# A change to a kernel

A Trainium2 kernel in Tile for eight cores. Each change is traced through the code before it is run; then its result is given, and at the end why.

## The inputs

From the reference program:

~~~python
D_MODEL = 1024
BATCH = 1
SEQ = 2048
DEPTH = 1
G_GROUPS = 8
G_WIDTH = 512
G_HEAD = G_WIDTH // G_GROUPS
CHUNK = 128
R_WIDTH = 512
R_HEAD = 64
R_HEADS = R_WIDTH // R_HEAD
DECAY_LORA = 32
AAA_LORA = 32
GATE_LORA = 96
D_FF = 4 * D_MODEL
ALPHA = (2.0 * DEPTH) ** 0.25
BETA = (8.0 * DEPTH) ** -0.25
LN_EPS = 1e-5
GN_EPS = 64e-5
R_SHIFT_COLS = 3 * R_WIDTH + DECAY_LORA + AAA_LORA + GATE_LORA
IN_COLS = 2 * G_WIDTH + R_SHIFT_COLS + 2 * D_MODEL
kernel_name = 'hybrid_gmlp_rwkv7_deepnorm_adaln'
_first_inputs = setup_float32
~~~

The reference program's inputs, by name, type and shape, before any split over the cores:

~~~text
x: bfloat16 [1, 2048, 1024]
c: bfloat16 [1, 1024]
w_ada: bfloat16 [1, 1024, 6144]
b_ada: bfloat16 [1, 6144]
w_in: bfloat16 [1, 1024, 4768]
b_in: bfloat16 [1, 4768]
g_ln_v: bfloat16 [1, 512]
b_ln_v: bfloat16 [1, 512]
w_spatial: bfloat16 [1, 8, 128, 128]
b_spatial: bfloat16 [1, 8, 128]
mu_shift: bfloat16 [1, 1696]
w0: bfloat16 [1, 512]
w_decay_up: bfloat16 [1, 32, 512]
a0: bfloat16 [1, 512]
w_aaa_up: bfloat16 [1, 32, 512]
w_gate_up: bfloat16 [1, 96, 512]
k_k: bfloat16 [1, 512]
k_a: bfloat16 [1, 512]
r_k: bfloat16 [1, 8, 64]
gn_gain: bfloat16 [1, 512]
gn_bias: bfloat16 [1, 512]
w_branch_a: bfloat16 [1, 512, 1024]
w_branch_b: bfloat16 [1, 512, 1024]
w_out: bfloat16 [1, 1024, 1024]
b_out: bfloat16 [1, 1024]
ln1_g: bfloat16 [1, 1024]
ln1_b: bfloat16 [1, 1024]
w_ff1: bfloat16 [1, 1024, 4096]
b_ff1: bfloat16 [1, 4096]
w_ff2: bfloat16 [1, 4096, 1024]
b_ff2: bfloat16 [1, 1024]
ln2_g: bfloat16 [1, 1024]
ln2_b: bfloat16 [1, 1024]
~~~

## The kernel

This version passes the check below. Parts that the changes do not touch are left out, as marked.

~~~python
import numpy as np
import concourse.bass as bass
import concourse.tile as tile
from concourse import mybir
BF = mybir.dt.bfloat16
F32 = mybir.dt.float32
I32 = mybir.dt.int32
ALU = mybir.AluOpType
AF = mybir.ActivationFunctionType
AX = mybir.AxisListType
P = 128
D = 1024
TOK = 256
HALO = TOK + 1
KD = D // P
ALPHA = 2.0 ** 0.25
LN_EPS = 1e-5
GN_EPS = 64e-5
EM05 = float(np.exp(-0.5))
LAM = 40
GROUPS = [list(range(8))]
C_ID, C_MU, C_MD, C_MO, C_BLK, C_CEN, C_HS, C_N = 0, 128, 384, 512, 640, 768, 896, 1408
def input_shard_spec():
    return {}
# ... lines 25 to 28 left out
    row, col = i[:, None], i[None, :]
    blk16 = (row // 16) == (col // 16)
    blk64 = (row // 64) == (col // 64)
    big = float(2 ** LAM)
# ... lines 33 to 42 left out
def kernel(tc, ins, outs):
    nc = tc.nc
    PE, ACT, DVE, POOL, SP = nc.tensor, nc.scalar, nc.vector, nc.gpsimd, nc.sync
    out = outs[0]
    W = {k: v for k, v in ins.items()}
    from contextlib import ExitStack
    with ExitStack() as st:
        cpool = st.enter_context(tc.sbuf_pool(name="consts", bufs=1))
# ... lines 51 to 55 left out
        psum = st.enter_context(tc.psum_pool(name="psum", bufs=1))
        def mmps(shape=(P, 512), dt=F32, name="mm"):
            return psum.tile(list(shape), dt, name=name, tag="mm", bufs=2)
        def chps(shape=(P, 512), dt=F32, name="ch"):
            return psum.tile(list(shape), dt, name=name, tag="ch", bufs=4)
        def mk_alloc(pool):
            def alloc(shape, dt, name, tag=None, bufs=None):
                kw = {}
                if tag:
                    kw["tag"] = tag
                if bufs:
                    kw["bufs"] = bufs
                return pool.tile(list(shape), dt, name=name, **kw)
            return alloc
        A, B, C = mk_alloc(apool), mk_alloc(s1pool), mk_alloc(s2pool)
        pid_sp = SP.partition_id()
        pid_v = DVE.partition_id()
        onef = cpool.tile([P, 8], F32, name="onef")
        DVE.memset(onef[:], 1.0)
        ones = cpool.tile([1, P], BF, name="ones")
        DVE.memset(ones[:], 1.0)
        c_sb = cpool.tile([8, P], BF, name="c_sb")
        ACT.dma_start(out=c_sb[:], in_=W["c"].rearrange("o (k p) -> (o k) p", p=P))
        warm = cpool.tile([1, 8], F32, name="warm")
        ACT.activation(warm[:], onef[0:1, :], AF.Tanh)
        id8 = cpool.tile([8, 8], BF, name="id8")
# ... lines 82 to 88 left out
        bada1 = cpool.tile([1, 256], BF, name="bada1")
        SP.dma_start(out=bada1[:], in_=W["b_ada"][:, bass.ds(pid_sp * 256, 256)])
        x_sb = apool.tile([P, 2, D], BF, name="x_sb")
# ... lines 92 to 100 left out
        con = cpool.tile([P, C_N], BF, name="con")
        table = nc.inline_tensor(_constants(), name="ctable")
        ACT.dma_start(out=con[:], in_=table[:, :])
        ident = con[:, C_ID:C_ID + 128]
        prows = [cpool.tile([P, P], BF, name=f"prow{i}") for i in range(2)]
# ... lines 106 to 109 left out
        def prm(eng, g, name, ap, n, width=P):
            pidx[name] = g * P + nrow[g]
            eng.dma_start(out=prows[g][nrow[g]:nrow[g] + n, 0:width], in_=ap)
            nrow[g] += n
        def rows(ap):
            return ap.rearrange("o (n p) -> (o n) p", p=P)
# ... lines 116 to 126 left out
        wlora = cpool.tile([P, KD, 160], BF, name="wlora")
        win = W["w_in"].rearrange("o (k p) n -> p (o k) n", p=P)
        SP.dma_start(out=wlora[:], in_=win[:, :, 2560:2720])
        wup = cpool.tile([64, 512], BF, name="wup")
# ... lines 131 to 137 left out
        wgu = cpool.tile([96, 512], BF, name="wgu")
        wlist = []
        def wcols(ap, c0):
            return ap[:, :, c0:c0 + 512]
# ... lines 142 to 154 left out
        NBUF = 6
        def load_next():
            i = len(wt)
            if i >= len(wlist):
                return
            src = wlist[i]
            t = wpool.tile([P, src.shape[1], src.shape[2]], BF, name=f"w{i}", tag="w", bufs=NBUF)
            SP.dma_start(out=t[:], in_=src)
            wt.append(t)
        for _ in range(NBUF):
            load_next()
        neghalf = cpool.tile([P, 2], F32, name="neghalf")
        DVE.memset(neghalf[:], -0.5)
        lamb = cpool.tile([P, 1], F32, name="lamb")
        DVE.memset(lamb[:], -LAM * float(np.log(2.0)))
        flags = cpool.tile([P, 8], F32, name="flags")
        DVE.memset(flags[:], 1.0)
        DVE.memset(flags[:, 0:1], 0.0)
        flag = cpool.tile([P, 1], F32, name="flag")
# ... lines 174 to 176 left out
        cth = cpool.tile([P, 8], F32, name="cth")
        ACT.activation(cth[:], cps[:], AF.Tanh, scale=0.5)
        cat = cpool.tile([P, 8], F32, name="cat")
        DVE.scalar_tensor_tensor(cat[:], cth[:], 1.0, cps[:], ALU.add, ALU.mult)
        cact = cpool.tile([P, 8], BF, name="cact")
# ... lines 182 to 185 left out
        mrow = cpool.tile([1, 256], BF, name="mrow")
# ... lines 187 to 193 left out
        hx = cpool.tile([P, KD], F32, name="hx")
# ... lines 195 to 207 left out
        sh1 = cpool.tile([P, KD], F32, name="sh1")
        DVE.tensor_copy(sh1[:], mcp[:, 0:8])
        sc1 = cpool.tile([P, KD], F32, name="sc1")
        DVE.tensor_scalar(sc1[:], mcp[:, 8:16], 1.0, None, ALU.add)
        pc = cpool.tile([P, 2, P], F32, name="pc")
        def prm_cols(g):
            pps = mmps((P, P), BF, f"pps{g}")
            PE.transpose(pps[:], prows[g][:], ident)
            DVE.tensor_copy(pc[:, g, :], pps[:])
        prm_cols(0)
        def cols(name, n, i=0, rows_=slice(0, P)):
            j = pidx[name] + i
            return pc[rows_, j // P, j % P:j % P + n]
        def col(name, i=0, rows_=slice(0, P)):
            return cols(name, 1, i, rows_)
        ommu = cpool.tile([P, 14], F32, name="ommu")
        nfix = cpool.tile([P, 14], F32, name="nfix")
        nfl = cpool.tile([P, 1], F32, name="nfl")
# ... lines 226 to 230 left out
        w0h = cpool.tile([P, 4], F32, name="w0h")
        DVE.tensor_scalar(w0h[:], cols("w0", 4), 0.5, None, ALU.mult)
        a0h = cpool.tile([P, 4], F32, name="a0h")
        DVE.tensor_scalar(a0h[:], cols("a0", 4), 0.5, None, ALU.mult)
        kah = cpool.tile([P, 4], F32, name="kah")
        DVE.tensor_scalar(kah[:], cols("k_a", 4), 0.5, None, ALU.mult)
        kam = cpool.tile([P, 4], F32, name="kam")
        DVE.tensor_scalar(kam[:], cols("k_a", 4), -0.5, 1.0, ALU.mult, ALU.add)
        hT = apool.tile([P, KD, HALO + 1], BF, name="hT")
        hh = cpool.tile([P, KD], F32, name="hh")
# ... lines 241 to 248 left out
        zk = C([P, 4, TOK], BF, "zk", tag="d4", bufs=2)
        zr = A([P, 4, TOK], BF, "zr", tag="zr")
        zv = A([P, 4, TOK], BF, "zv", tag="zv")
        zl = B([P, TOK], F32, "zl", tag="zl")
        zx = B([64, TOK], BF, "zx", tag="zx")
        zg = A([96, TOK], F32, "zg", tag="zg")
        def shifted(lhs, m, pj, wj, dst):
            ps = chps((P, HALO), F32, "zps")
            for k in range(KD):
                PE.matmul(ps[0:m, :], lhs(k), hT[:, k, 0:HALO], start=(k == 0), stop=(k == KD - 1))
            t1 = B([P, TOK], F32, "t1", tag="t1", bufs=3)
            rr = slice(0, m)
            ACT.activation(
                t1[rr, :], ps[rr, 0:TOK], AF.Identity, bias=pc[rr, 0, pj:pj + 1], scale=pc[rr, 0, wj:wj + 1]
            )
            oj = (pj - pidx["b_rkv"]) if pj < pidx["b_rkv"] + 12 else 12 + pj - pidx["b_l1"]
            POOL.tensor_tensor(t1[rr, 0:1], t1[rr, 0:1], nfix[rr, oj:oj + 1], ALU.add)
            DVE.scalar_tensor_tensor(
                dst, ps[rr, 1:HALO], ommu[rr, oj:oj + 1], t1[rr, :], ALU.mult, ALU.add
            )
# ... lines 269 to 279 left out
        f8 = B([P, 2, 1040], F32, "f8", tag="f8")
        thd = f8[:, 0, 0:1024].rearrange("p (t s) -> p t s", t=4)
        tha = C([P, 4, TOK], BF, "tha", tag="OR", bufs=4)
# ... lines 283 to 298 left out
        cs = f8[:, 0, :].rearrange("p (a b) -> p a b", a=8)
# ... lines 300 to 307 left out
        E2 = C([P, 8, 130], BF, "E2", tag="d2", bufs=2)
        ACT.activation(E2[:], cm[:], AF.Exp, bias=lamb[:], scale=-1.0)
        E0 = C([P, 8, 130], BF, "E0", tag="d2", bufs=2)
        ACT.activation(E0[:], cs[:], AF.Exp)
        eL = B([P, 8], BF, "eL", tag="eL")
        DVE.tensor_scalar(eL[:], E1[:, :, 129:130].squeeze(2), float(2 ** LAM), None, ALU.mult)
        kks = C([P, 4, TOK], BF, "kks", tag="BG", bufs=3)
        for t in range(4):
            DVE.tensor_scalar(kks[:, t, :], zk[:, t, :], col("k_k", t), None, ALU.mult)
        sq = C([P, 4, TOK], BF, "sq", tag="KG", bufs=3)
        ACT.activation(sq[:], kks[:], AF.Square)
        ssp = mmps((P, 16), F32, "ssp")
        for c in range(2):
            for t in range(4):
# ... lines 322 to 324 left out
                )
        def rsqrt(src, n, op, val, scale, name):
            x = B([P, n], F32, name + "x", tag="rqx")
            if op == "max":
                DVE.tensor_scalar(x[:], src, val, None, ALU.max)
            else:
                DVE.tensor_scalar(x[:], src, scale, val, ALU.mult, ALU.add)
            xm = B([P, n], F32, name + "m", tag="rqm")
            DVE.tensor_scalar(xm[:], x[:], -0.5, None, ALU.mult)
            s = B([P, n], I32, name + "s", tag="rqs")
            DVE.tensor_scalar(s[:], x[:].bitcast(I32), 1, None, ALU.arith_shift_right)
            y = B([P, n], I32, name + "y", tag="rqy")
            DVE.tensor_scalar(y[:], s[:], -1.0, float(0x5F3759DF), ALU.mult, ALU.add)
            cur = y[:].bitcast(F32)
            for it in range(2):
                q = B([P, n], F32, f"{name}q{it}", tag=f"rqq{it}")
                DVE.tensor_tensor(q[:], cur, cur, ALU.mult)
                q2 = B([P, n], F32, f"{name}r{it}", tag=f"rqr{it}")
                DVE.tensor_tensor(q2[:], q[:], xm[:], ALU.mult)
                y2 = B([P, n], F32, f"{name}z{it}", tag=f"rqz{it}")
                DVE.scalar_tensor_tensor(y2[:], q2[:], 1.5, cur, ALU.add, ALU.mult)
                cur = y2[:]
            return cur
# ... lines 348 to 356 left out
        for tt in range(2):
# ... lines 358 to 361 left out
            DVE.tensor_tensor(kkn[:, 2 * tt:2 * tt + 2, :], ps[:], kks[:, 2 * tt:2 * tt + 2, :], ALU.mult)
        nb = C([P, 4, TOK], BF, "nb", tag="OR", bufs=4)
        t2 = C([P, 4, TOK], BF, "t2", tag="KG", bufs=3)
        DVE.tensor_scalar(t2[:], tha[:], -0.5, -0.5, ALU.mult, ALU.add)
        DVE.tensor_tensor(nb[:], kkn[:], t2[:], ALU.mult)
        kp = C([P, 4, TOK], BF, "kp", tag="BG", bufs=3)
        t3 = C([P, 4, TOK], BF, "t3", tag="KG", bufs=3)
        for t in range(4):
            DVE.tensor_scalar(t3[:, t, :], tha[:, t, :], kah[:, t:t + 1], kam[:, t:t + 1], ALU.mult, ALU.add)
        DVE.tensor_tensor(kp[:], zk[:], t3[:], ALU.mult)
        for t in range(4):
            shifted(lambda k: wt[WR][:, k, t * P:(t + 1) * P], P, pidx["b_rkv"] + t, pidx["mu_rkv"] + t, zr[:, t, :])
# ... lines 374 to 378 left out
        def bcast_row(eng, ap, n, name):
            t = cpool.tile([P, n], BF, name=name)
            eng.dma_start(out=t[:], in_=ap.broadcast_to([P, n]))
            return t
# ... lines 383 to 385 left out
        POOL.dma_start(out=wsp[:], in_=W["w_spatial"].rearrange("o g t s -> t (o g) s"))
        bsp = cpool.tile([8, P], BF, name="bsp")
        POOL.dma_start(out=bsp[:], in_=W["b_spatial"].rearrange("o g t -> (o g) t"))
        b_vg = cpool.tile([1, 512], BF, name="b_vg")
        POOL.dma_start(out=b_vg[:], in_=b_in[:, 512:1024])
        POOL.dma_start(out=wgu[:], in_=W["w_gate_up"].rearrange("o k n -> (o k) n"))
# ... lines 392 to 394 left out
        bada2 = cpool.tile([1, 512], BF, name="bada2")
        prm_cols(1)
        bgh = cpool.tile([P, 16], F32, name="bgh")
        DVE.tensor_scalar(bgh[:], cols("b_g", 16), 0.5, None, ALU.mult)
        rkm = cpool.tile([P, 4, P], BF, name="rkm")
# ... lines 400 to 415 left out
        mrow2 = cpool.tile([1, 512], BF, name="mrow2")
# ... lines 417 to 422 left out
        rk1 = A([P, 4, TOK], BF, "rk1", tag="rk1")
# ... lines 424 to 426 left out
        SI = B([P, 8, 1024], BF, "SI", tag="SI")
        AR = SI[:, 0:2, :].rearrange("p x (t c a s) -> p (x t) c a s", t=2, c=2, a=2)
        BS, KS, AT, RT, BH, KH = [SI[:, 2 + i, :].rearrange("p (t c s) -> p t c s", t=4, c=2) for i in range(6)]
# ... lines 430 to 441 left out
        for p in range(2):
            pr = slice(64 * p, 64 * p + 64)
            POOL.tensor_tensor(
                dPL[pr], ident[pr, 64 * p:64 * p + 64].unsqueeze(1).broadcast_to([64, 8, 64]),
                E0[pr, :, 129:130].broadcast_to([64, 8, 64]), ALU.mult,
            )
        big = float(2 ** LAM)
        mUb = con[:, C_MU:C_MU + 256].unsqueeze(1).broadcast_to([P, 2, 256])
        mDb = con[:, C_MD:C_MD + 128].unsqueeze(1).broadcast_to([P, 4, P])
        mOb = con[:, C_MO:C_MO + 128].unsqueeze(1).broadcast_to([P, 4, P])
        idb = ident.unsqueeze(1).broadcast_to([P, 4, P])
        ytile = [psum.tile([P, 4, 2, 64], F32, name=f"ybank{c}", tag=f"y{c}", bufs=1) for c in range(2)]
        zrow = cpool.tile([1, 512], BF, name="zrow")
        POOL.memset(zrow[:], 0.0)
        for c in range(2):
            PE.matmul(ytile[c][:].rearrange("s t p d -> s (t p d)"), ones[:], zrow[:], start=True, stop=False)
        GT, MT, LAST = [], [], []
        m0 = C([P, 4, 64], BF, "m0", tag="m0")
        n0 = C([P, 4, 64], BF, "n0", tag="n0")
        dplv = dPL[:].rearrange("p (t c) j -> p t c j", c=2)
        def prods(pairs):
            ps = chps((P, 4, P), F32, "prod")
            for q in range(4):
                lh, rh = pairs(q)
                PE.matmul(ps[:, q, :], lh, rh, start=True, stop=True)
            return ps
        def evac(eng, dst, ps, add=None):
            if add is not None:
                DVE.tensor_tensor(dst, ps[:], add, ALU.add)
            elif eng is ACT:
                ACT.copy(dst, ps[:])
            else:
                DVE.tensor_copy(dst, ps[:])
        def run_pair(*gens):
            live = list(gens)
            while live:
                for g in list(live):
                    try:
                        next(g)
                    except StopIteration:
                        live.remove(g)
        for c in range(2):
            ORs = [C([P, 4, 256], BF, f"OR{c}{p}", tag="OR", bufs=4) for p in range(2)]
            bhts = [C([P, 4, 64], BF, f"bht{c}{p}", tag="bht", bufs=4) for p in range(2)]
            khts = [C([P, 4, 64], BF, f"kht{c}{p}", tag="kht", bufs=4) for p in range(2)]
            Vts = [C([P, 4, 64], BF, f"Vt{c}{p}", tag="Vt", bufs=4) for p in range(2)]
            def tok_major(src, name, dsts):
                ps = chps((P, 4, P), BF, name)
                for t in range(4):
                    PE.transpose(ps[:, t, :], src[:, t, c, :], ident)
                for p in range(2):
                    DVE.tensor_copy(dsts[p], ps[:, :, p * 64:(p + 1) * 64])
# ... lines 494 to 501 left out
            def item(p):
                pr = slice(64 * p, 64 * p + 64)
                nm = lambda s: f"{s}{c}{p}"
                BG = C([P, 4, 256], BF, nm("BG"), tag="BG", bufs=3)
                for tt in range(2):
                    ps = chps((P, 2, 256), F32, "bg")
                    for j in range(2):
                        t = 2 * tt + j
                        PE.matmul(ps[:, j, :], BS[pr, t, c, :], AR[pr, t, c, :, :].rearrange("p a s -> p (a s)"), start=True, stop=True)
                    DVE.tensor_tensor(BG[:, 2 * tt:2 * tt + 2, :], ps[:], mUb, ALU.mult)
                yield
                Au = C([P, 4, P], BF, nm("Au"), tag="q1", bufs=2)
                ps = chps((P, 4, P), F32, "ag")
                for t in range(4):
                    PE.matmul(ps[:, t, :], AR[pr, t, c, 0, :], BS[pr, t, c, :], start=True, stop=True)
                ACT.activation(Au[:], ps[:], AF.Copy, scale=big)
                Dm = C([P, 4, P], BF, nm("Dm"), tag="d8", bufs=2)
                DVE.tensor_tensor(Dm[:], Au[:], mDb, ALU.mult)
                OR = ORs[p]
                DVE.tensor_tensor(OR[:, :, 0:P], Au[:], mOb, ALU.mult)
                yield
                DT = BG[:, :, 0:P]
                Q0 = C([P, 4, P], BF, nm("Q0"), tag="q0", bufs=2)
                DVE.tensor_tensor(Q0[:], DT, idb, ALU.add)
                def mk(name, tag):
                    return C([P, 4, P], BF, nm(name), tag=tag, bufs=2)[:]
                def mk2(name, tag):
                    t_ = C([P, 2, 4, P], BF, nm(name), tag=tag, bufs=2)
                    return t_[:, 0], t_[:, 1]
# ... lines 531 to 533 left out
                if p == 0:
                    ps = chps((P, 4, P), F32, "vtp")
                    for t in range(4):
                        PE.matmul(ps[:, t, :], zv[:, t, c * P:(c + 1) * P], con[:, C_CEN:C_CEN + 128], start=True, stop=True)
                    for q in range(2):
                        ACT.copy(Vts[q][:], ps[:, :, q * 64:(q + 1) * 64])
                yield
                KG = C([P, 4, 256], BF, nm("KG"), tag="KG", bufs=3)
# ... lines 542 to 575 left out
                if p == 0:
                    tok_major(BH, "bhp", [b_[:] for b_ in bhts])
                    tok_major(KH, "khp", [b_[:] for b_ in khts])
                yield
                ET, E_ = mk2("ET", "d2")
# ... lines 581 to 626 left out
            LAST = last
# ... lines 628 to 638 left out
        mnall = B([64, 8, 8, P], BF, "mnall", tag="SI")
        with tc.collective(replica_groups=GROUPS, shared_outs=[mnall[:]], sems=1) as cc:
            (recv2,) = cc.sems
            inc = cc.remote_dma_broadcast_einops(mnall[:], send[:], remote_sem=recv2, repeat="R p u f -> S p R u f")
            cc.wait_inc(recv2, inc, acquire=[mnall[:]])
        uT = A([P, 4, TOK], BF, "uT", tag="uT")
        for t in range(4):
            ps = mmps((P, TOK), F32, "ups")
            for k in range(KD):
                PE.matmul(ps[:], wt[WU][:, k, t * P:(t + 1) * P], hT[:, k, 1:HALO], start=(k == 0), stop=(k == KD - 1))
            ACT.activation(uT[:, t, :], ps[:], AF.Gelu_apprx_tanh, bias=col("b_u", t))
# ... lines 650 to 652 left out
        for a in range(2):
# ... lines 654 to 656 left out
            PE.matmul(ps[:], ones[:], b_vg[:], start=False, stop=True)
            vg = A([P, 512], F32, "vg", tag="vg", bufs=1)
            ACT.activation(vg[:], ps[:], AF.Gelu_apprx_tanh)
            s6 = A([P, 6], F32, "s6", tag="s6", bufs=2)
# ... lines 661 to 686 left out
        gt1h = cpool.tile([P, D], F32, name="gt1h")
        gt2b = cpool.tile([P, D], F32, name="gt2b")
# ... lines 689 to 698 left out
        gc = cpool.tile([P, KD], F32, name="gc")
        bc = cpool.tile([P, KD], F32, name="bc")
        s2 = cpool.tile([P, KD], F32, name="s2")
        DVE.tensor_scalar(s2[:], m2p[:, 8:16], 1.0, None, ALU.add)
        DVE.tensor_tensor(gc[:], s2[:], cols("ln1_g", 8), ALU.mult)
        DVE.tensor_tensor(bc[:], s2[:], cols("ln1_b", 8), ALU.mult)
        DVE.tensor_tensor(bc[:], bc[:], m2p[:, 0:8], ALU.add)
        DVE.tensor_scalar(gt1h[:], gt1h[:], 0.5, None, ALU.mult)
        bo2 = cpool.tile([1, 2, D], BF, name="bo2")
        POOL.dma_start(out=bo2[:, 0], in_=W["b_out"][:, :])
        POOL.dma_start(out=bo2[:, 1], in_=W["b_ff2"][:, :])
        DVE.tensor_scalar(bo2[:, 0], bo2[:, 0], 2.0, None, ALU.mult)
        thgt = A([P, 2, 8, TOK], BF, "thgt", tag="thg")
# ... lines 712 to 730 left out
        sg = A([96, TOK], BF, "sg", tag="sg")
        sgt = A([96, TOK], BF, "sgt", tag="sgt")
        ACT.activation(sgt[:], zg[0:96, :], AF.Tanh, scale=0.5)
        DVE.tensor_scalar(sg[:], sgt[:], 0.5, 0.5, ALU.mult, ALU.add)
        gT = C([P, 4, TOK], BF, "gT", tag="d4", bufs=2)
        gG = A([P, 4, TOK], BF, "gG", tag="gG")
        gB = A([P, 4, TOK], BF, "gB", tag="gB")
        bv = C([P, 4, TOK], BF, "bv", tag="d2", bufs=2)
        for tt in range(2):
            ps = mmps((P, 2, TOK), F32, "ggp")
            for j in range(2):
                t = 2 * tt + j
                PE.matmul(ps[:, j, :], wgu[:, t * P:(t + 1) * P], sg[:], start=True, stop=True)
            ACT.copy(gT[:, 2 * tt:2 * tt + 2, :], ps[:])
            ps = mmps((P, 2, TOK), F32, "bop")
            for j in range(2):
                t = 2 * tt + j
                PE.matmul(ps[:, j, :], rkm[:, t, :], rk1[:, t, :], start=True, stop=True)
            DVE.tensor_tensor(bv[:, 2 * tt:2 * tt + 2, :], ps[:], zv[:, 2 * tt:2 * tt + 2, :], ALU.mult)
        for t in range(4):
            ACT.activation(gG[:, t, :], gT[:, t, :], AF.Copy, scale=col("gn_gain", t))
            DVE.scalar_tensor_tensor(gB[:, t, :], bv[:, t, :], col("gn_bias", t), gT[:, t, :], ALU.add, ALU.mult)
        Sallt = B([64, 2, 8, 4, 64], BF, "Sall", tag="f8")
        Salls = [Sallt[:, p] for p in range(2)]
        Sst = C([P, 2, 4, 2, 64], BF, "Sst", tag="OR", bufs=4)
        POOL.memset(Sst[:], 0.0)
        for p in range(2):
            POOL.memset(Salls[p][:, 0], 0.0)
        for r in range(7):
            for p in range(2):
                ps = chps((64, 4, 64), F32, f"pfx{p}")
                for t in range(4):
                    PE.matmul(ps[:, t, :], ident[0:64, 0:64], mnall[:, r, p * 4 + t, 64:128], start=True, stop=(r == 0))
                    if r:
                        PE.matmul(ps[:, t, :], mnall[:, r, p * 4 + t, 0:64], Salls[p][:, r, t, :], start=False, stop=True)
                if p:
                    ACT.copy(Salls[p][:, r + 1], ps[:])
                else:
                    DVE.tensor_copy(Salls[p][:, r + 1], ps[:])
        for p in range(2):
            DVE.tensor_copy(
                Sst[64 * p:64 * p + 64, 0, :, p, :],
                Salls[p][:, bass.ds(pid_v, 1)].rearrange("j o t i -> j (o t) i"),
            )
        ps = chps((P, 4, P), F32, "s1p")
        for t in range(4):
            PE.matmul(ps[:, t, :], MTb[:, t, :], Sst[:, 0, t].rearrange("j p i -> j (p i)"), start=True, stop=True)
        for p in range(2):
            pr = slice(64 * p, 64 * p + 64)
            DVE.tensor_tensor(Sst[pr, 1, :, p, :], ps[pr, :, 64 * p:64 * p + 64], n0[pr], ALU.add)
        ybT = A([P, 4, TOK], BF, "ybT", tag="uT")
        for c in range(2):
            for t in range(4):
                PE.matmul(
                    ytile[c][:, t].rearrange("s p d -> s (p d)"), GT[c][:, t, :],
                    Sst[:, c, t].rearrange("j p i -> j (p i)"), start=False, stop=(t == 3),
                )
            ysq = C([P, 8, 64], BF, "ysq", tag="q0", bufs=2)
            ysum = C([P, 8], F32, "ysum", tag="ysum", bufs=2)
            v = ytile[c][:].rearrange("s t p d -> s (t p) d")
            ACT.activation(ysq[:], v, AF.Square)
            DVE.tensor_reduce(ysum[:], ysq[:], AX.X, ALU.add)
            rg = rsqrt(ysum[:], 8, "add", GN_EPS, 1.0 / 64.0, f"rg{c}")
            yn = C([P, 8, 64], BF, "yn", tag="q1", bufs=2)
            DVE.tensor_tensor(yn[:], v, rg.unsqueeze(2).broadcast_to([P, 8, 64]), ALU.mult)
            yps = chps((P, 4, P), BF, "yps")
            for t in range(4):
                PE.transpose(yps[:, t, :], yn[:].rearrange("s h d -> s (h d)")[:, t * P:(t + 1) * P], ident)
            y1 = C([P, 4, P], BF, "y1", tag="V3", bufs=4)
            cs_ = slice(c * P, (c + 1) * P)
            DVE.tensor_tensor(y1[:], yps[:], gG[:, :, cs_], ALU.mult)
            DVE.tensor_tensor(ybT[:, :, cs_], y1[:], gB[:, :, cs_], ALU.add)
        mid.close()
        latepool = st.enter_context(tc.sbuf_pool(name="late", bufs=1, reuse_waits="tile"))
        L = mk_alloc(latepool)
        rb = {}
        for nme in ("ln1_g", "ln1_b", "ln2_g", "ln2_b"):
            rb[nme] = L([P, D], BF, "rb_" + nme)
            POOL.dma_start(out=rb[nme][:], in_=W[nme].broadcast_to([P, D]))
        G1 = L([P, D], F32, "G1")
        B1 = L([P, D], F32, "B1")
        DVE.tensor_scalar(B1[:], rb["ln1_b"][:], ALPHA, None, ALU.mult)
        DVE.tensor_scalar(G1[:], rb["ln1_g"][:], ALPHA, None, ALU.mult)
        def layer_norm_stats(h, name):
            st6 = L([P, 2, 6], F32, name + "6", tag=name + "6", bufs=2)
            for j in range(2):
                DVE.bn_stats(st6[:, j, :], h[:, j * 512:(j + 1) * 512])
            mv = L([P, 2], F32, name + "mv", tag=name + "mv", bufs=2)
            DVE.bn_aggr(mv[:], st6[:].rearrange("p a b -> p (a b)"))
            ve = L([P, 1], F32, name + "ve", tag=name + "ve", bufs=2)
            DVE.tensor_scalar(ve[:], mv[:, 1:2], LN_EPS, None, ALU.add)
            rs = L([P, 1], F32, name + "rs", tag=name + "rs", bufs=2)
            POOL.tensor_tensor(rs[:], ve[:], neghalf[:, 0:1], ALU.pow)
            return mv, rs
        h2T = L([P, KD, TOK], BF, "h2T", tag="h2T")
        res = L([P, 2, D], F32, "res", tag="res")
        mT = L([P, 8, TOK], BF, "mT", tag="mT")
        for a in range(2):
# ... lines 829 to 840 left out
            for j in range(2):
                sl = slice(j * 512, (j + 1) * 512)
                ps = chps((P, 512), F32, "ops")
                for k in range(KD):
                    PE.matmul(ps[:], mT[:, k, ts_], wt[WO + j][:, k, :], start=(k == 0), stop=False)
                PE.matmul(ps[:], ones[:], bo2[:, 0, sl], start=False, stop=True)
                DVE.tensor_tensor(h1[:, sl], ps[:], gt1h[:, sl], ALU.mult)
                DVE.scalar_tensor_tensor(h1[:, sl], x_sb[:, a, sl], ALPHA, h1[:, sl], ALU.mult, ALU.add)
            mv, rs = layer_norm_stats(h1, "l1")
# ... lines 850 to 860 left out
            POOL.tensor_tensor(res[:, a, :], n1[:], G1[:], ALU.mult)
            POOL.tensor_tensor(res[:, a, :], res[:, a, :], B1[:], ALU.add)
# ... lines 863 to 866 left out
        for a in range(2):
            for i in range(3):
                ps = mmps((P, 4, P), F32, "f1s")
# ... lines 870 to 880 left out
        for i in range(3, 8):
            for jj in range(2):
                rl = L([P, 2, TOK], BF, "rl2", tag="rl", bufs=3)
                for j in range(2):
                    t = 2 * jj + j
                    ps = mmps((P, TOK), F32, "f1p")
# ... lines 887 to 892 left out
        f2 = [
            [chps((P, 512), F32, f"f2p{a}{j}") if a == 0 else psum.tile([P, 512], F32, name=f"f2p{a}{j}", tag=f"y{j}", bufs=1)
# ... lines 895 to 897 left out
        def ff2_part(a, j, k0, k1):
            for k in range(k0, k1):
                PE.matmul(
                    f2[a][j][:], ff[:, k, a * P:(a + 1) * P], wt[WF2 + k // 4][:, k % 4, j * 512:(j + 1) * 512],
                    start=(k == 0), stop=False,
                )
# ... lines 904 to 908 left out
        for a in range(2):
            ho = L([P, D], F32, "ho", tag="h1", bufs=2)
            for j in range(2):
# ... lines 912 to 914 left out
                PE.matmul(ps[:], ones[:], bo2[:, 1, sl], start=False, stop=True)
                DVE.tensor_tensor(ho[:, sl], ps[:], gt2b[:, sl], ALU.mult)
                DVE.tensor_tensor(ho[:, sl], ho[:, sl], res[:, a, sl], ALU.add)
            mv, rs = layer_norm_stats(ho, "l2")
            on = L([P, D], BF, "on", tag="n1", bufs=2)
            DVE.tensor_scalar(on[:], ho[:], mv[:, 0:1], rs[:], ALU.subtract, ALU.mult)
# ... lines 921 to 931 left out
~~~

## The check

Each version is built for the chip and then run in the instruction-level simulator with its race detector on. The run must end, and the outputs must be finite and agree with the reference within bounds. A version can fail by a data race, a semaphore race, a deadlock, NaN or inf, wrong values, a read of memory that it has not written, or a refusal by the build. The simulator fills memory that was never written with NaN and refuses most reads of bytes that still belong to an earlier tile. Tile gives a tile its slot at its first write; tiles of one tag take their slots in the order in which the code first writes them, while other ready work may be reordered; a deadlock over slots is found when the kernel is built.

## Change 1, to the kernel above

~~~diff
--- before.py
+++ after.py
@@ -72,8 +72,15 @@
         pid_v = DVE.partition_id()
         onef = cpool.tile([P, 8], F32, name="onef")
         DVE.memset(onef[:], 1.0)
+        twos = cpool.tile([1, P], BF, name="twos")
+        DVE.memset(twos[:], 2.0)
         ones = cpool.tile([1, P], BF, name="ones")
         DVE.memset(ones[:], 1.0)
+        zrow = cpool.tile([1, 512], BF, name="zrow")
+        DVE.memset(zrow[:], 0.0)
+        wrm = mmps((P, 512), F32, "wrm")
+        for _ in range(8):
+            PE.matmul(wrm[:], zrow[:, 0:P], zrow[:], start=True, stop=True)
         c_sb = cpool.tile([8, P], BF, name="c_sb")
         ACT.dma_start(out=c_sb[:], in_=W["c"].rearrange("o (k p) -> (o k) p", p=P))
         warm = cpool.tile([1, 8], F32, name="warm")
@@ -308,14 +315,15 @@
         E2 = C([P, 8, 130], BF, "E2", tag="d2", bufs=2)
         ACT.activation(E2[:], cm[:], AF.Exp, bias=lamb[:], scale=-1.0)
         E0 = C([P, 8, 130], BF, "E0", tag="d2", bufs=2)
-        ACT.activation(E0[:], cs[:], AF.Exp)
+        e0_ins = ACT.activation(E0[:], cs[:], AF.Exp)
         eL = B([P, 8], BF, "eL", tag="eL")
         DVE.tensor_scalar(eL[:], E1[:, :, 129:130].squeeze(2), float(2 ** LAM), None, ALU.mult)
         kks = C([P, 4, TOK], BF, "kks", tag="BG", bufs=3)
         for t in range(4):
             DVE.tensor_scalar(kks[:, t, :], zk[:, t, :], col("k_k", t), None, ALU.mult)
         sq = C([P, 4, TOK], BF, "sq", tag="KG", bufs=3)
-        ACT.activation(sq[:], kks[:], AF.Square)
+        for t in range(4):
+            ACT.activation(sq[:, t, :], zk[:, t, :], AF.Square, scale=col("k_k", t))
         ssp = mmps((P, 16), F32, "ssp")
         for c in range(2):
             for t in range(4):
@@ -362,12 +370,12 @@
             DVE.tensor_tensor(kkn[:, 2 * tt:2 * tt + 2, :], ps[:], kks[:, 2 * tt:2 * tt + 2, :], ALU.mult)
         nb = C([P, 4, TOK], BF, "nb", tag="OR", bufs=4)
         t2 = C([P, 4, TOK], BF, "t2", tag="KG", bufs=3)
-        DVE.tensor_scalar(t2[:], tha[:], -0.5, -0.5, ALU.mult, ALU.add)
+        POOL.tensor_scalar(t2[:], tha[:], -0.5, -0.5, ALU.mult, ALU.add)
         DVE.tensor_tensor(nb[:], kkn[:], t2[:], ALU.mult)
         kp = C([P, 4, TOK], BF, "kp", tag="BG", bufs=3)
         t3 = C([P, 4, TOK], BF, "t3", tag="KG", bufs=3)
         for t in range(4):
-            DVE.tensor_scalar(t3[:, t, :], tha[:, t, :], kah[:, t:t + 1], kam[:, t:t + 1], ALU.mult, ALU.add)
+            POOL.tensor_scalar(t3[:, t, :], tha[:, t, :], kah[:, t:t + 1], kam[:, t:t + 1], ALU.mult, ALU.add)
         DVE.tensor_tensor(kp[:], zk[:], t3[:], ALU.mult)
         for t in range(4):
             shifted(lambda k: wt[WR][:, k, t * P:(t + 1) * P], P, pidx["b_rkv"] + t, pidx["mu_rkv"] + t, zr[:, t, :])
@@ -445,14 +453,34 @@
                 dPL[pr], ident[pr, 64 * p:64 * p + 64].unsqueeze(1).broadcast_to([64, 8, 64]),
                 E0[pr, :, 129:130].broadcast_to([64, 8, 64]), ALU.mult,
             )
+        sg = A([96, TOK], BF, "sg", tag="sg")
+        sgt = A([96, TOK], BF, "sgt", tag="sgt")
+        ACT.activation(sgt[:], zg[0:96, :], AF.Tanh, scale=0.5)
+        DVE.tensor_scalar(sg[:], sgt[:], 0.5, 0.5, ALU.mult, ALU.add)
+        gT = C([P, 4, TOK], BF, "gT", tag="d4", bufs=2)
+        gG = A([P, 4, TOK], BF, "gG", tag="gG")
+        gB = A([P, 4, TOK], BF, "gB", tag="gB")
+        bv = C([P, 4, TOK], BF, "bv", tag="d2", bufs=2)
+        for tt in range(2):
+            ps = mmps((P, 2, TOK), F32, "ggp")
+            for j in range(2):
+                t = 2 * tt + j
+                PE.matmul(ps[:, j, :], wgu[:, t * P:(t + 1) * P], sg[:], start=True, stop=True)
+            ACT.copy(gT[:, 2 * tt:2 * tt + 2, :], ps[:])
+            ps = mmps((P, 2, TOK), F32, "bop")
+            for j in range(2):
+                t = 2 * tt + j
+                PE.matmul(ps[:, j, :], rkm[:, t, :], rk1[:, t, :], start=True, stop=True)
+            DVE.tensor_tensor(bv[:, 2 * tt:2 * tt + 2, :], ps[:], zv[:, 2 * tt:2 * tt + 2, :], ALU.mult)
+        for t in range(4):
+            ACT.activation(gG[:, t, :], gT[:, t, :], AF.Copy, scale=col("gn_gain", t))
+            DVE.scalar_tensor_tensor(gB[:, t, :], bv[:, t, :], col("gn_bias", t), gT[:, t, :], ALU.add, ALU.mult)
         big = float(2 ** LAM)
-        mUb = con[:, C_MU:C_MU + 256].unsqueeze(1).broadcast_to([P, 2, 256])
+        mUb = con[:, C_MU:C_MU + P].unsqueeze(1).broadcast_to([P, 2, P])
         mDb = con[:, C_MD:C_MD + 128].unsqueeze(1).broadcast_to([P, 4, P])
         mOb = con[:, C_MO:C_MO + 128].unsqueeze(1).broadcast_to([P, 4, P])
         idb = ident.unsqueeze(1).broadcast_to([P, 4, P])
         ytile = [psum.tile([P, 4, 2, 64], F32, name=f"ybank{c}", tag=f"y{c}", bufs=1) for c in range(2)]
-        zrow = cpool.tile([1, 512], BF, name="zrow")
-        POOL.memset(zrow[:], 0.0)
         for c in range(2):
             PE.matmul(ytile[c][:].rearrange("s t p d -> s (t p d)"), ones[:], zrow[:], start=True, stop=False)
         GT, MT, LAST = [], [], []
@@ -482,15 +510,17 @@
                         live.remove(g)
         for c in range(2):
             ORs = [C([P, 4, 256], BF, f"OR{c}{p}", tag="OR", bufs=4) for p in range(2)]
-            bhts = [C([P, 4, 64], BF, f"bht{c}{p}", tag="bht", bufs=4) for p in range(2)]
-            khts = [C([P, 4, 64], BF, f"kht{c}{p}", tag="kht", bufs=4) for p in range(2)]
-            Vts = [C([P, 4, 64], BF, f"Vt{c}{p}", tag="Vt", bufs=4) for p in range(2)]
+            bhtt, khtt, Vtt = [C([P, 4, P], BF, f"{n}{c}", tag=n, bufs=2) for n in ("bht", "kht", "Vt")]
+            bhts, khts, Vts = [[x[:, :, 64 * p:64 * p + 64] for p in range(2)] for x in (bhtt, khtt, Vtt)]
             def tok_major(src, name, dsts):
                 ps = chps((P, 4, P), BF, name)
                 for t in range(4):
                     PE.transpose(ps[:, t, :], src[:, t, c, :], ident)
-                for p in range(2):
-                    DVE.tensor_copy(dsts[p], ps[:, :, p * 64:(p + 1) * 64])
+                if len(dsts) == 1:
+                    DVE.tensor_copy(dsts[0], ps[:])
+                else:
+                    for p in range(2):
+                        DVE.tensor_copy(dsts[p], ps[:, :, p * 64:(p + 1) * 64])
             mt = C([P, 4, 64], BF, f"mt{c}", tag="mt", bufs=2)
             if c == 0:
                 MTb = C([P, 4, P], BF, "MTb", tag="MTb")
@@ -508,7 +538,13 @@
                     for j in range(2):
                         t = 2 * tt + j
                         PE.matmul(ps[:, j, :], BS[pr, t, c, :], AR[pr, t, c, :, :].rearrange("p a s -> p (a s)"), start=True, stop=True)
-                    DVE.tensor_tensor(BG[:, 2 * tt:2 * tt + 2, :], ps[:], mUb, ALU.mult)
+                    u = slice(2 * tt, 2 * tt + 2)
+                    DVE.tensor_tensor(BG[:, u, 0:P], ps[:, :, 0:P], mUb, ALU.mult)
+                    ACT.activation(BG[:, u, P:256], ps[:, :, P:256], AF.Copy, scale=big)
+                    POOL.affine_select(
+                        out=BG[:, u, P:256], in_=BG[:, u, P:256], pattern=[[0, 2], [1, P]], compare_op=ALU.is_ge,
+                        fill=0.0, base=0, channel_multiplier=-1,
+                    )
                 yield
                 Au = C([P, 4, P], BF, nm("Au"), tag="q1", bufs=2)
                 ps = chps((P, 4, P), F32, "ag")
@@ -518,7 +554,7 @@
                 Dm = C([P, 4, P], BF, nm("Dm"), tag="d8", bufs=2)
                 DVE.tensor_tensor(Dm[:], Au[:], mDb, ALU.mult)
                 OR = ORs[p]
-                DVE.tensor_tensor(OR[:, :, 0:P], Au[:], mOb, ALU.mult)
+                POOL.tensor_tensor(OR[:, :, 0:P], Au[:], mOb, ALU.mult)
                 yield
                 DT = BG[:, :, 0:P]
                 Q0 = C([P, 4, P], BF, nm("Q0"), tag="q0", bufs=2)
@@ -535,8 +571,7 @@
                     ps = chps((P, 4, P), F32, "vtp")
                     for t in range(4):
                         PE.matmul(ps[:, t, :], zv[:, t, c * P:(c + 1) * P], con[:, C_CEN:C_CEN + 128], start=True, stop=True)
-                    for q in range(2):
-                        ACT.copy(Vts[q][:], ps[:, :, q * 64:(q + 1) * 64])
+                    ACT.copy(Vtt[:], ps[:])
                 yield
                 KG = C([P, 4, 256], BF, nm("KG"), tag="KG", bufs=3)
                 for tt in range(2):
@@ -574,8 +609,8 @@
                 T0 = mk("T0", "q1")
                 evac(DVE, T0, prods(lambda u: (D8[:, u, :], Q2[:, u, :])), add=Q2)
                 if p == 0:
-                    tok_major(BH, "bhp", [b_[:] for b_ in bhts])
-                    tok_major(KH, "khp", [b_[:] for b_ in khts])
+                    tok_major(BH, "bhp", [bhtt[:]])
+                    tok_major(KH, "khp", [khtt[:]])
                 yield
                 ET, E_ = mk2("ET", "d2")
                 evac(ACT, ET, prods(lambda u: (OR[:, u, 0:P], T0[:, u, :])))
@@ -641,12 +676,63 @@
             (recv2,) = cc.sems
             inc = cc.remote_dma_broadcast_einops(mnall[:], send[:], remote_sem=recv2, repeat="R p u f -> S p R u f")
             cc.wait_inc(recv2, inc, acquire=[mnall[:]])
+        Sallt = B([64, 2, 8, 4, 64], BF, "Sall", tag="f8")
+        Salls = [Sallt[:, p] for p in range(2)]
+        Sst = C([P, 2, 4, 2, 64], BF, "Sst", tag="OR", bufs=4)
+        POOL.memset(Sst[:], 0.0)
+        for p in range(2):
+            POOL.memset(Salls[p][:, 0], 0.0)
+        for r in range(7):
+            for p in range(2):
+                ps = chps((64, 4, 64), F32, f"pfx{p}")
+                for t in range(4):
+                    PE.matmul(ps[:, t, :], ident[0:64, 0:64], mnall[:, r, p * 4 + t, 64:128], start=True, stop=(r == 0))
+                    if r:
+                        PE.matmul(ps[:, t, :], mnall[:, r, p * 4 + t, 0:64], Salls[p][:, r, t, :], start=False, stop=True)
+                if p:
+                    ACT.copy(Salls[p][:, r + 1], ps[:])
+                else:
+                    DVE.tensor_copy(Salls[p][:, r + 1], ps[:])
+        for p in range(2):
+            DVE.tensor_copy(
+                Sst[64 * p:64 * p + 64, 0, :, p, :],
+                Salls[p][:, bass.ds(pid_v, 1)].rearrange("j o t i -> j (o t) i"),
+            )
+        ps = chps((P, 4, P), F32, "s1p")
+        for t in range(4):
+            PE.matmul(ps[:, t, :], MTb[:, t, :], Sst[:, 0, t].rearrange("j p i -> j (p i)"), start=True, stop=True)
+        for p in range(2):
+            pr = slice(64 * p, 64 * p + 64)
+            DVE.tensor_tensor(Sst[pr, 1, :, p, :], ps[pr, :, 64 * p:64 * p + 64], n0[pr], ALU.add)
+        ybT = A([P, 4, TOK], BF, "ybT", tag="zr")
+        for c in range(2):
+            for t in range(4):
+                PE.matmul(
+                    ytile[c][:, t].rearrange("s p d -> s (p d)"), GT[c][:, t, :],
+                    Sst[:, c, t].rearrange("j p i -> j (p i)"), start=False, stop=(t == 3),
+                )
+            ysq = C([P, 8, 64], BF, "ysq", tag="q0", bufs=2)
+            ysum = C([P, 8], F32, "ysum", tag="ysum", bufs=2)
+            v = ytile[c][:].rearrange("s t p d -> s (t p) d")
+            ACT.activation(ysq[:], v, AF.Square)
+            DVE.tensor_reduce(ysum[:], ysq[:], AX.X, ALU.add)
+            rg = rsqrt(ysum[:], 8, "add", GN_EPS, 1.0 / 64.0, f"rg{c}")
+            yn = C([P, 8, 64], BF, "yn", tag="q1", bufs=2)
+            DVE.tensor_tensor(yn[:], v, rg.unsqueeze(2).broadcast_to([P, 8, 64]), ALU.mult)
+            yps = chps((P, 4, P), BF, "yps")
+            for t in range(4):
+                PE.transpose(yps[:, t, :], yn[:].rearrange("s h d -> s (h d)")[:, t * P:(t + 1) * P], ident)
+            y1 = C([P, 4, P], BF, "y1", tag="V3", bufs=4)
+            cs_ = slice(c * P, (c + 1) * P)
+            DVE.tensor_tensor(y1[:], yps[:], gG[:, :, cs_], ALU.mult)
+            DVE.tensor_tensor(ybT[:, :, cs_], y1[:], gB[:, :, cs_], ALU.add)
         uT = A([P, 4, TOK], BF, "uT", tag="uT")
         for t in range(4):
             ps = mmps((P, TOK), F32, "ups")
             for k in range(KD):
                 PE.matmul(ps[:], wt[WU][:, k, t * P:(t + 1) * P], hT[:, k, 1:HALO], start=(k == 0), stop=(k == KD - 1))
-            ACT.activation(uT[:, t, :], ps[:], AF.Gelu_apprx_tanh, bias=col("b_u", t))
+            with tc.issue_after(e0_ins.ins):
+                ACT.activation(uT[:, t, :], ps[:], AF.Gelu_apprx_tanh, bias=col("b_u", t))
         load_next()
         yaT = A([P, 4, TOK], BF, "yaT", tag="yaT")
         vns = []
@@ -656,7 +742,8 @@
                 PE.matmul(ps[:], hT[:, k, 1 + a * P:1 + (a + 1) * P], wt[WVG][:, k, :], start=(k == 0), stop=False)
             PE.matmul(ps[:], ones[:], b_vg[:], start=False, stop=True)
             vg = A([P, 512], F32, "vg", tag="vg", bufs=1)
-            ACT.activation(vg[:], ps[:], AF.Gelu_apprx_tanh)
+            with tc.issue_after(e0_ins.ins):
+                ACT.activation(vg[:], ps[:], AF.Gelu_apprx_tanh)
             s6 = A([P, 6], F32, "s6", tag="s6", bufs=2)
             DVE.bn_stats(s6[:], vg[:])
             mv = A([P, 2], F32, "mv", tag="mv", bufs=2)
@@ -707,7 +794,6 @@
         bo2 = cpool.tile([1, 2, D], BF, name="bo2")
         POOL.dma_start(out=bo2[:, 0], in_=W["b_out"][:, :])
         POOL.dma_start(out=bo2[:, 1], in_=W["b_ff2"][:, :])
-        DVE.tensor_scalar(bo2[:, 0], bo2[:, 0], 2.0, None, ALU.mult)
         thgt = A([P, 2, 8, TOK], BF, "thgt", tag="thg")
         thg = [thgt[:, i] for i in range(2)]
         for i in range(2):
@@ -728,78 +814,6 @@
                     PE.matmul(ps[:, j, :], wt[WBA][:, k, ct * P:(ct + 1) * P], yaT[:, k, :], start=(k == 0), stop=(k == 3))
             DVE.scalar_tensor_tensor(ma[:, 2 * cc2:2 * cc2 + 2, :], thg[0][:, 2 * cc2:2 * cc2 + 2, :], 1.0, ps[:], ALU.add, ALU.mult)
         load_next()
-        sg = A([96, TOK], BF, "sg", tag="sg")
-        sgt = A([96, TOK], BF, "sgt", tag="sgt")
-        ACT.activation(sgt[:], zg[0:96, :], AF.Tanh, scale=0.5)
-        DVE.tensor_scalar(sg[:], sgt[:], 0.5, 0.5, ALU.mult, ALU.add)
-        gT = C([P, 4, TOK], BF, "gT", tag="d4", bufs=2)
-        gG = A([P, 4, TOK], BF, "gG", tag="gG")
-        gB = A([P, 4, TOK], BF, "gB", tag="gB")
-        bv = C([P, 4, TOK], BF, "bv", tag="d2", bufs=2)
-        for tt in range(2):
-            ps = mmps((P, 2, TOK), F32, "ggp")
-            for j in range(2):
-                t = 2 * tt + j
-                PE.matmul(ps[:, j, :], wgu[:, t * P:(t + 1) * P], sg[:], start=True, stop=True)
-            ACT.copy(gT[:, 2 * tt:2 * tt + 2, :], ps[:])
-            ps = mmps((P, 2, TOK), F32, "bop")
-            for j in range(2):
-                t = 2 * tt + j
-                PE.matmul(ps[:, j, :], rkm[:, t, :], rk1[:, t, :], start=True, stop=True)
-            DVE.tensor_tensor(bv[:, 2 * tt:2 * tt + 2, :], ps[:], zv[:, 2 * tt:2 * tt + 2, :], ALU.mult)
-        for t in range(4):
-            ACT.activation(gG[:, t, :], gT[:, t, :], AF.Copy, scale=col("gn_gain", t))
-            DVE.scalar_tensor_tensor(gB[:, t, :], bv[:, t, :], col("gn_bias", t), gT[:, t, :], ALU.add, ALU.mult)
-        Sallt = B([64, 2, 8, 4, 64], BF, "Sall", tag="f8")
-        Salls = [Sallt[:, p] for p in range(2)]
-        Sst = C([P, 2, 4, 2, 64], BF, "Sst", tag="OR", bufs=4)
-        POOL.memset(Sst[:], 0.0)
-        for p in range(2):
-            POOL.memset(Salls[p][:, 0], 0.0)
-        for r in range(7):
-            for p in range(2):
-                ps = chps((64, 4, 64), F32, f"pfx{p}")
-                for t in range(4):
-                    PE.matmul(ps[:, t, :], ident[0:64, 0:64], mnall[:, r, p * 4 + t, 64:128], start=True, stop=(r == 0))
-                    if r:
-                        PE.matmul(ps[:, t, :], mnall[:, r, p * 4 + t, 0:64], Salls[p][:, r, t, :], start=False, stop=True)
-                if p:
-                    ACT.copy(Salls[p][:, r + 1], ps[:])
-                else:
-                    DVE.tensor_copy(Salls[p][:, r + 1], ps[:])
-        for p in range(2):
-            DVE.tensor_copy(
-                Sst[64 * p:64 * p + 64, 0, :, p, :],
-                Salls[p][:, bass.ds(pid_v, 1)].rearrange("j o t i -> j (o t) i"),
-            )
-        ps = chps((P, 4, P), F32, "s1p")
-        for t in range(4):
-            PE.matmul(ps[:, t, :], MTb[:, t, :], Sst[:, 0, t].rearrange("j p i -> j (p i)"), start=True, stop=True)
-        for p in range(2):
-            pr = slice(64 * p, 64 * p + 64)
-            DVE.tensor_tensor(Sst[pr, 1, :, p, :], ps[pr, :, 64 * p:64 * p + 64], n0[pr], ALU.add)
-        ybT = A([P, 4, TOK], BF, "ybT", tag="uT")
-        for c in range(2):
-            for t in range(4):
-                PE.matmul(
-                    ytile[c][:, t].rearrange("s p d -> s (p d)"), GT[c][:, t, :],
-                    Sst[:, c, t].rearrange("j p i -> j (p i)"), start=False, stop=(t == 3),
-                )
-            ysq = C([P, 8, 64], BF, "ysq", tag="q0", bufs=2)
-            ysum = C([P, 8], F32, "ysum", tag="ysum", bufs=2)
-            v = ytile[c][:].rearrange("s t p d -> s (t p) d")
-            ACT.activation(ysq[:], v, AF.Square)
-            DVE.tensor_reduce(ysum[:], ysq[:], AX.X, ALU.add)
-            rg = rsqrt(ysum[:], 8, "add", GN_EPS, 1.0 / 64.0, f"rg{c}")
-            yn = C([P, 8, 64], BF, "yn", tag="q1", bufs=2)
-            DVE.tensor_tensor(yn[:], v, rg.unsqueeze(2).broadcast_to([P, 8, 64]), ALU.mult)
-            yps = chps((P, 4, P), BF, "yps")
-            for t in range(4):
-                PE.transpose(yps[:, t, :], yn[:].rearrange("s h d -> s (h d)")[:, t * P:(t + 1) * P], ident)
-            y1 = C([P, 4, P], BF, "y1", tag="V3", bufs=4)
-            cs_ = slice(c * P, (c + 1) * P)
-            DVE.tensor_tensor(y1[:], yps[:], gG[:, :, cs_], ALU.mult)
-            DVE.tensor_tensor(ybT[:, :, cs_], y1[:], gB[:, :, cs_], ALU.add)
         mid.close()
         latepool = st.enter_context(tc.sbuf_pool(name="late", bufs=1, reuse_waits="tile"))
         L = mk_alloc(latepool)
@@ -807,10 +821,6 @@
         for nme in ("ln1_g", "ln1_b", "ln2_g", "ln2_b"):
             rb[nme] = L([P, D], BF, "rb_" + nme)
             POOL.dma_start(out=rb[nme][:], in_=W[nme].broadcast_to([P, D]))
-        G1 = L([P, D], F32, "G1")
-        B1 = L([P, D], F32, "B1")
-        DVE.tensor_scalar(B1[:], rb["ln1_b"][:], ALPHA, None, ALU.mult)
-        DVE.tensor_scalar(G1[:], rb["ln1_g"][:], ALPHA, None, ALU.mult)
         def layer_norm_stats(h, name):
             st6 = L([P, 2, 6], F32, name + "6", tag=name + "6", bufs=2)
             for j in range(2):
@@ -843,7 +853,7 @@
                 ps = chps((P, 512), F32, "ops")
                 for k in range(KD):
                     PE.matmul(ps[:], mT[:, k, ts_], wt[WO + j][:, k, :], start=(k == 0), stop=False)
-                PE.matmul(ps[:], ones[:], bo2[:, 0, sl], start=False, stop=True)
+                PE.matmul(ps[:], twos[:], bo2[:, 0, sl], start=False, stop=True)
                 DVE.tensor_tensor(h1[:, sl], ps[:], gt1h[:, sl], ALU.mult)
                 DVE.scalar_tensor_tensor(h1[:, sl], x_sb[:, a, sl], ALPHA, h1[:, sl], ALU.mult, ALU.add)
             mv, rs = layer_norm_stats(h1, "l1")
@@ -858,15 +868,15 @@
                     ACT.activation(d, tp[:, k, :], AF.Identity, bias=bc[:, k:k + 1], scale=gc[:, k:k + 1])
                 else:
                     DVE.tensor_scalar(d, tp[:, k, :], gc[:, k:k + 1], bc[:, k:k + 1], ALU.mult, ALU.add)
-            POOL.tensor_tensor(res[:, a, :], n1[:], G1[:], ALU.mult)
-            POOL.tensor_tensor(res[:, a, :], res[:, a, :], B1[:], ALU.add)
+            POOL.tensor_tensor(res[:, a, :], n1[:], rb["ln1_g"][:], ALU.mult)
+            POOL.tensor_tensor(res[:, a, :], res[:, a, :], rb["ln1_b"][:], ALU.add)
         load_next()
         load_next()
         load_next()
         ff = L([P, 32, TOK], BF, "ff", tag="ff")
         for a in range(2):
             for i in range(3):
-                ps = mmps((P, 4, P), F32, "f1s")
+                ps = (chps if i % 2 else mmps)((P, 4, P), F32, "f1s")
                 rl = L([P, 4, P], BF, "rl", tag="rl", bufs=3)
                 for t in range(4):
                     for k in range(KD):
@@ -883,7 +893,7 @@
                 rl = L([P, 2, TOK], BF, "rl2", tag="rl", bufs=3)
                 for j in range(2):
                     t = 2 * jj + j
-                    ps = mmps((P, TOK), F32, "f1p")
+                    ps = (chps if j else mmps)((P, TOK), F32, "f1p")
                     for k in range(KD):
                         PE.matmul(ps[:], wt[WF1 + i][:, k, t * P:(t + 1) * P], h2T[:, k, :], start=(k == 0), stop=(k == KD - 1))
                     ACT.activation(rl[:, j, :], ps[:], AF.Relu, bias=col("b_ff1", i * 4 + t))
@@ -914,7 +924,7 @@
                 ps = f2[a][j]
                 PE.matmul(ps[:], ones[:], bo2[:, 1, sl], start=False, stop=True)
                 DVE.tensor_tensor(ho[:, sl], ps[:], gt2b[:, sl], ALU.mult)
-                DVE.tensor_tensor(ho[:, sl], ho[:, sl], res[:, a, sl], ALU.add)
+                DVE.scalar_tensor_tensor(ho[:, sl], res[:, a, sl], ALPHA, ho[:, sl], ALU.mult, ALU.add)
             mv, rs = layer_norm_stats(ho, "l2")
             on = L([P, D], BF, "on", tag="n1", bufs=2)
             DVE.tensor_scalar(on[:], ho[:], mv[:, 0:1], rs[:], ALU.subtract, ALU.mult)
~~~

### Trace

1. Hunks in order.
- `twos`, an early `zrow` on DVE, and eight PE matmuls into `wrm` (tag `mm`, 2 banks).
- `e0_ins` is kept. `sq` is now computed on ACT from `zk`, per t, with a scale pointer.
- `t2` and `t3` move to POOL.
- The gate block (`sg`, `gT`, `gG`, `gB`, `bv`; tags `d4`, `d2`, `mm`) moves before the chunk loop. `mUb` shrinks to [P,2,128], and the old `zrow` goes.
- `bht`, `kht`, `Vt`: four [P,4,64] slots per tag become two of [P,4,128], with halves as views.
- The BG mask splits into DVE, ACT and POOL `affine_select`. OR's first half moves to POOL.
- `Vtt` and `tok_major` evacuate whole tiles.
- The state block (`Sallt`, `Sst`, `ybT`) moves before `uT`, and `ybT` takes tag `zr`. Gelu calls go under `issue_after`.
- The doubling of `bo2` is replaced by `twos`. `G1` and `B1` go, and ALPHA moves into the final add.
- `f1s` and `f1p` alternate between `mm` and `ch`.

2. Are the warm-up operands written before use? `DVE.memset(zrow[:], 0.0)` precedes `PE.matmul(wrm[:], zrow[:, 0:P], zrow[:], ...)`. The shapes are lhsT [1,128], rhs [1,512] and output [128,512] fp32, which is 2 KiB and one bank. Each trip has `start=True`, so trips 0, 4 and 7 overwrite with zero. No one reads `wrm`; its slot frees after the eighth matmul and the third `mm` tile reuses it. The ytile opening matmul still reads `ones` and `zrow`, both in `cpool` and live to the end. The PSUM total stays 2 + 4 + 2 = 8 banks.

3. Is `sq` the same quantity? `kks` was `zk * k_k`, then squared. ACT computes func(scale*in + bias), so `Square` with `scale=col("k_k", t)` gives (zk*k_k)^2 without the intermediate bf16 rounding. t = 0..3 fill all four planes. `kks` is still written for `kkn`, so nothing loses its writer.

4. Are `t2` and `t3` legal on POOL? `tha`, `kah`, `kam` and the outputs are all SBUF tiles, so the ban on PSUM is not touched. The DVE readers `nb` and `kp` depend on tracked tiles. The first-write order inside tag `KG` remains `sq`, `t2`, `t3`.

5. Does the moved gate block have its inputs? `zg` comes from the shifted projections, and `wgu` is loaded by `POOL.dma_start(out=wgu[:], ...)` ahead of the new place. `rkm` and `rk1` are declared before it; their filling lines are left out, but lie in the ranges right after those declarations. `gn_gain` and `gn_bias` come from `pc`, after `prm_cols(1)`.
In the printed lines the `d4` order is now `zk`, `gT`, then any item tiles. `zk` is last seen in `kp`. `gT` frees after `gB` at t = 3, and neither depends on the loop. In the printed lines the `d2` order has `E2`, `E0`, `bv`, then `ET`: `E0`'s last printed reader is the `dPL` product just above, and `bv`'s last reader is `gB`. No wait runs backwards. `ggp` and `bop` each take an `mm` bank and are evacuated before the next pair.

6. Does the split BG mask give the same matrix? For tt=0 u is 0:2, for tt=1 u is 2:4. The first half is [128,2,128] times `mUb` of the same shape. The second half is scaled by 2^40, then `affine_select` with value column - partition keeps column >= partition, an inclusive upper triangle. Rows are `BS` tokens and columns `AR` tokens, so a token sees itself and earlier ones, as the recurrence needs. The old second mask sits in `_constants`, which is left out; its `big` fits this factor.
Can the unmasked scale overflow and poison? The existing `Au` applies the same `scale=big` to the AR-BS products before masking. A power-of-two scale adds no rounding.
DVE and ACT read one bank of `ps`; Tile serializes two engines on the same bank. POOL works only on SBUF, in place on the same partitions.

7. Does another use of the narrower `mUb` break? The printed lines show only BG. KG's mask lies in lines left out, so it stays open. The printed `DT = BG[:, :, 0:P]` beside `Dm = Au*mDb` makes the first half of MU look like a block mask, which would not suit a full strict KG mask. That is an inference, not a closing line.

8. Are the combined tiles filled? `bhtt` is [128,4,128] bf16, 1024 bytes per partition; two slots equal four of 512. `tok_major(BH, "bhp", [bhtt[:]])` copies all of `ps`, and view p covers columns 64p to 64p+64, exactly the old copies. `Vtt` is copied once the same way. c=0 takes slot 0, c=1 takes slot 1, so no reuse wait arises. POOL's write to OR reads `Au` and `mOb`, both SBUF. `Au` in `q1` frees after `Dm` and this write, neither of which waits on `T0`.

9. Is the state block ready in its new place? `mnall` is acquired by `cc.wait_inc(recv2, inc, acquire=[mnall[:]])` just above. Rounds: r=0 stops at the identity product; r=3 reads `Salls[p][:, 3]`, written in round 2; r=6 writes index 7. Index 0 is memset. `pfx` uses `ch`, evacuated each time. `Sst` in `OR` (4 slots) follows the four ORs, so it reuses the oldest, whose readers belong to chunk 0. `MTb`, `GT` and `n0` are chunk-loop results. `gG` and `gB` now come from the earlier block.

10. Does `ybT` on tag `zr` hit a live reader? `zr` and `ybT` are both [128,4,256] bf16. Printed lines show `zr` filled and no printed read after the chunk loop; the slot wait covers readers traced earlier. `uT` now keeps its own slot, which matters because the old sharing would have put `uT`'s first write after `ybT`. Later readers of `ybT` lie in omitted lines under the same Python name.

11. Can `issue_after` form a cycle? The edge runs from each Gelu to the E0 exponential, traced far earlier on the same ACT engine. E0 depends on no Gelu result. `.ins` as an attribute is not shown elsewhere; nothing printed contradicts it.

12. Is the tail arithmetic equal? twos·b_out equals ones·(2·b_out); bf16 doubling is exact. Old `res` was n1·ALPHA·g + ALPHA·b; the new one is n1·g + b, and ALPHA enters in `scalar_tensor_tensor(ho, res, ALPHA, ho, mult, add)`. All operands are SBUF. The `late` pool loses two 4 KiB tiles, and `twos` adds a small row.

13. Can the alternating banks starve `f2`? f1 tiles i=0,1,2 use `mm`, `ch`, `mm`; the j=1 tiles use `ch`. Each is evacuated by Relu, and the two `f2` tiles in `ch` come afterwards, with four slots available. No hold-and-wait is seen.

14. Weighing: no certain fault was met. The riskiest new access is the in-place POOL select on BG, closed by its inclusive triangle and tracked SBUF dependencies. The remaining doubt is a hidden KG use of `mUb`, or a hidden reader of `G1` or `B1`. The forecast is a pass.

Verdict before the run: it passes the check (chance of passing: 81 in 100).

### Result

The version passed the check.

## Why change 1 passed

A near version deadlocked:

~~~text
concourse.bass_interp.DeadlockException: Deadlock detected!
Tile w10_1846 (needed by I-1847, InstDMACopy from kernel.py::169) is waiting for a slot of tag 'w' of pool 'weights' (bufs=6); all of that tag's slots are held by w4_183, w5_185, w6_379, w7_551, w8_605, w9_667.
Tile ups_1826 (needed by I-1827, InstMatmult from kernel.py::733) is waiting for a slot of tag 'mm' of pool 'psum' (bufs=2); all of that tag's slots are held by ups_1806, ups_1816.
Tile uT_1805 (needed by I-1815, InstActivation from kernel.py::735) is waiting for a slot of tag 'uT' (without tag= or offset=, a tile's tag is its name) of pool 'acts' (bufs=1); all of that tag's slots are held by ybT_1728.
[cut]
~~~

From that version to this one:

~~~diff
--- before.py
+++ after.py
@@ -705,5 +705,5 @@
             pr = slice(64 * p, 64 * p + 64)
             DVE.tensor_tensor(Sst[pr, 1, :, p, :], ps[pr, :, 64 * p:64 * p + 64], n0[pr], ALU.add)
-        ybT = A([P, 4, TOK], BF, "ybT", tag="uT")
+        ybT = A([P, 4, TOK], BF, "ybT", tag="zr")
         for c in range(2):
             for t in range(4):
~~~

The move carries the state block above `uT`, and with it the first write of `ybT`. Before the change `ybT` shared tag `uT`, but stood after `uT`'s first write in the code, so the pool `acts` (bufs=1) gave `uT` the slot first. Once the block is moved that order reverses.

The line that keeps it right is `ybT = A([P, 4, TOK], BF, "ybT", tag="zr")`. `zr` and `ybT` have the same shape and dtype, and no printed line reads `zr` after the chunk loop.

The near version, with `tag="uT"`, shows what it prevents. `uT_1805` waits for the slot held by `ybT_1728`. The Gelu that would empty `ups_1806` cannot write `uT`, so `ups_1806` and `ups_1816` hold both `mm` slots and `ups_1826` waits. `w10_1846` waits too, with `w4_183` to `w9_667` holding all six weight slots. The readers of `ybT` stand in left-out lines, likely later and needing `mm` banks or weights from behind this point, so `ybT` is never released; the message is cut before showing that link.

The deciding rule comes from the message and the check's text: a tile takes its slot at first write, in code order within a tag, and a cycle is found at build.

On a chip. No chip run of this version is shown, and a pass in the simulator leaves that open.

The trace in hindsight. The forecast was right. Step 10 decided it: it saw that "the old sharing would have put `uT`'s first write after `ybT`". It did not carry that on to the full `mm` and `w` tags, and step 14 ranked the BG select as the riskiest access instead.

Step 6's "the same `scale=big` to the AR-BS products" is true of `Au`, but it supports the new half only by likeness: `Au` uses `AR[pr, t, c, 0, :]`, index 0, while the scaled BG half holds index 1. The select still discards the rejected values.

Steps 5, 7 and 10 rested on left-out lines (the fillings of `rkm` and `rk1`, KG's mask, the readers of `zr`). The pass settles, for the simulator, the doubts about KG's use of `mUb` and about hidden readers of `G1` or `B1`.

To carry over. When a block is moved above another tile's first write, check each bufs=1 tag the two share: the tile now written first keeps the slot until its last reader, and if that reader needs something that itself waits for the other tile, the build deadlocks.
